# A change to a kernel

A Trainium2 kernel in raw Bass. Each change is traced through the code before it is run; then its result is given, and at the end why.

## The inputs

From the reference program:

~~~python
D_MODEL = 1024
BATCH = 1
SEQ = 2048
DEPTH = 1
N_MIXERS = 4
EPS = 1e-6
Q_BLOCK = 128
CHUNK = 64
ML_HEADS = 8
ML_DV = D_MODEL // ML_HEADS
ML_DQK = D_MODEL // (2 * ML_HEADS)
SB_HEADS = 16
SB_DH = D_MODEL // SB_HEADS
FX_HEADS = 16
FX_DH = D_MODEL // FX_HEADS
GLA_HEADS = 4
GLA_DK = D_MODEL // (2 * GLA_HEADS)
GLA_DV = D_MODEL // GLA_HEADS
GLA_RANK = 16
GLA_TAU = 16.0
D_FF = ((8 * D_MODEL + 3 * 256 - 1) // (3 * 256)) * 256
ML_IN = 2 * ML_HEADS * ML_DQK + 2 * ML_HEADS * ML_DV + 2 * ML_HEADS
SB_IN = 3 * SB_HEADS * SB_DH
FX_IN = 4 * FX_HEADS * FX_DH + FX_HEADS
GLA_IN = 2 * GLA_HEADS * GLA_DK + 2 * GLA_HEADS * GLA_DV + GLA_RANK
kernel_name = 'hybrid_mlstm_stickbreak_fox_gla_trunk'
_drawn_inputs = setup_inputs
def setup_inputs(seed: int = 0) -> dict:
    key = jax.random.key(seed)
    keys = jax.random.split(key, 26)
    f32 = jnp.float32
    def nrm(i, shape, scale):
        return jax.random.normal(keys[i], shape, f32) * scale
    n_ml = len(range(0, DEPTH, N_MIXERS))
    n_sb = len(range(1, DEPTH, N_MIXERS))
    n_fx = len(range(2, DEPTH, N_MIXERS))
    n_gla = len(range(3, DEPTH, N_MIXERS))
    d = D_MODEL
    ml_b_if = jnp.concatenate([
        jnp.broadcast_to(nrm(10, (n_ml, ML_HEADS), 0.1), (n_ml, ML_HEADS)),
        jnp.linspace(3.0, 6.0, ML_HEADS, dtype=f32)[None, :] + nrm(11, (n_ml, ML_HEADS), 0.1)], axis=-1)
    return {
        'x': nrm(0, (BATCH, SEQ, d), 1.0),
        'mix_norm_g': 1.0 + nrm(1, (DEPTH, d), 0.05),
        'ffn_norm_g': 1.0 + nrm(2, (DEPTH, d), 0.05),
        'ffn_w_gate': nrm(3, (DEPTH, d, D_FF), d ** -0.5),
        'ffn_w_up': nrm(4, (DEPTH, d, D_FF), d ** -0.5),
        'ffn_w_down': nrm(5, (DEPTH, D_FF, d), D_FF ** -0.5),
        'ml_w_in': nrm(6, (n_ml, d, ML_IN), d ** -0.5),
        'ml_b_if': ml_b_if,
        'ml_norm_g': 1.0 + nrm(7, (n_ml, ML_HEADS * ML_DV), 0.05),
        'ml_w_out': nrm(8, (n_ml, ML_HEADS * ML_DV, d), (ML_HEADS * ML_DV) ** -0.5),
        'sb_w_in': nrm(9, (n_sb, d, SB_IN), d ** -0.5),
        'sb_w_out': nrm(12, (n_sb, SB_HEADS * SB_DH, d), (SB_HEADS * SB_DH) ** -0.5),
        'fx_w_in': nrm(13, (n_fx, d, FX_IN), d ** -0.5),
        'fx_b_f': jnp.linspace(2.0, 5.0, FX_HEADS, dtype=f32)[None, :] + nrm(14, (n_fx, FX_HEADS), 0.1),
        'fx_q_norm_g': 1.0 + nrm(15, (n_fx, FX_DH), 0.05),
        'fx_k_norm_g': 1.0 + nrm(16, (n_fx, FX_DH), 0.05),
        'fx_w_out': nrm(17, (n_fx, FX_HEADS * FX_DH, d), (FX_HEADS * FX_DH) ** -0.5),
        'gla_w_in': nrm(18, (n_gla, d, GLA_IN), d ** -0.5),
        'gla_w_gate_up': nrm(19, (n_gla, GLA_RANK, GLA_HEADS * GLA_DK), GLA_RANK ** -0.5),
        'gla_b_gate': nrm(20, (n_gla, GLA_HEADS * GLA_DK), 0.1),
        'gla_norm_g': 1.0 + nrm(21, (n_gla, GLA_HEADS * GLA_DV), 0.05),
        'gla_w_out': nrm(22, (n_gla, GLA_HEADS * GLA_DV, d), (GLA_HEADS * GLA_DV) ** -0.5),
    }
def setup_inputs(seed=0):
    import zlib
    import numpy as np
    out = dict(_drawn_inputs(seed))
    spreads = {}
    factors = {}
    for name, (base, spread) in spreads.items():
        noise = np.random.default_rng([zlib.crc32(name.encode()), seed]).standard_normal(out[name].shape)
        drawn = base * np.exp(spread * noise) if base else spread * noise
        out[name] = jnp.asarray(drawn.astype(out[name].dtype))
    for name, factor in factors.items():
        out[name] = (out[name] * factor).astype(out[name].dtype)
    return out
~~~

## The kernel

This version passes the check below. Parts that the changes do not touch are left out, as marked.

~~~python
from contextlib import ExitStack
import concourse.bass as bass
from concourse import mybir
F32 = mybir.dt.float32
F32R = mybir.dt.float32r
BF16 = mybir.dt.bfloat16
ALU = mybir.AluOpType
ACT = mybir.ActivationFunctionType
AX_X = mybir.AxisListType.X
P = 128
D = 1024
SEQ = 2048
HEADS = 8
# ... lines 14 to 18 left out
HALVES = 2
TOK = SEQ // HALVES
TILES = TOK // P
NB = 512
TBS = TOK // NB
VW = DV + 1
BLOCKS = 24
GROUPS = FF // (2 * P)
# ... lines 27 to 31 left out
PG = BLOCKS // 2
PU = 7 * PG
# ... lines 34 to 38 left out
OP_UNITS = 16
# ... lines 40 to 58 left out
def down_load_of(kind, n):
    return next(i for i, (k, a, b, _) in enumerate(DOWN_LOADS) if k == kind and a <= n < b)
def unit_at(g, q):
    if g < 2:
        return 2 * g + q if q < 2 else 4 + g if q == 2 else 3 + 4 * g + q
    if g == PG - 1 and q > 4:
        return 7 * g + 11 - q
    return 7 * g + q
def unit_of(n):
    return next((g, q) for g in range(PG) for q in range(7) if unit_at(g, q) == n)
def act_at(h, g, i):
    n = (2 * i - 1 + g if i < 3 else 2 + 2 * g + i) if g < 2 else 4 * g + i
    return h * 4 * PG + n
def dve_at(h, g, i):
    n = (g + 1 if i == 1 else 2 * g + i + 1) if g < 2 else 3 * g + i
    return h * 3 * PG + n
def sum_at(h, g, i):
    n = (2 * g + i if i < 3 else 2 * i - 1 + g) if g < 2 else 4 * g + i
    return h * 4 * PG + n
OUT_ORDER = ([(0, 0), (1, 0)] + [pair for c in range(3, 8) for pair in ((c - 3, 1), (c - 1, 0))]
             + [(5, 1), (6, 1), (7, 0), (7, 1)])
def out_at(h, c, jj):
    return h * 16 + OUT_ORDER.index((c, jj)) + 1
def made_of(i, part=0):
    return i if i < 4 else 4 + 3 * (i - 4) + part
def mlstm_layer(nc, x, mix_norm_g, ffn_norm_g, w_gate, w_up, w_down, w_in, b_if, norm_g, w_out, out):
# ... lines 85 to 91 left out
    with ExitStack() as ctx:
# ... lines 93 to 96 left out
        def region(nbytes):
            at = top[0]
            top[0] += -(-nbytes // 32) * 32
            return at
        def place(name, at, shape, dt):
            return nc.alloc_sbuf_tensor_at(name, shape, dt, offset=at)
# ... lines 103 to 107 left out
        KB = 1024
        r_u = region(64 * KB)
        r_v = region(TILES * HEADS * VW * 4)
        r_q = region(32 * KB + 512)
        r_a = region(16 * KB)
        r_b = region(16 * KB)
        r_c = region(28 * KB + HEADS * VW * 4)
        u_hi = place("u_hi", r_u, [P, TBS, KD, NB], F32R)
        u_lo = place("u_lo", r_u + 32 * KB, [P, TBS, KD, NB], F32R)
        t23_op = place("t23_op", r_c, [P, 2, 2, 4, NB], F32R)
        t4_op = place("t4_op", r_v, [P, 4, 2, 4, P], F32R)
        x_at = [r_q + 16 * KB, r_a, r_a + 4 * KB, r_a + 8 * KB, r_q + 20 * KB, r_q + 24 * KB, r_q + 28 * KB,
                r_v + 28 * KB]
        x_in = [place(f"x_in{i}", at, [P, D], F32) for i, at in enumerate(x_at)]
        gain1 = place("gain1", r_q + 12 * KB, [P, D], F32)
        t_rows0 = [place(f"t_rows0_{i}", r_u + (16 + 2 * i) * KB, [P, NB], F32) for i in range(3)]
        raw_first = place("raw_first", r_c + 24 * KB, [P, KD, 2 * P], F32)
        pring_at = [r_a + 12 * KB, r_q + 8 * KB, r_b + 8 * KB, r_q, r_q + 4 * KB, r_q + 12 * KB]
        pring = [place(f"pring{i}", at, [P, 2, NB], F32R) for i, at in enumerate(pring_at)]
        raw = [place(f"raw{s}", at, [P, KD, 2 * P], F32) for s, at in enumerate((r_b, r_v + 16 * KB))]
        pkept = [[place(f"pkept{s}_{i}", r_q + at * KB, [P, NB], F32) for i, at in enumerate(ats)]
                 for s, ats in enumerate(((20, 22, 16, 18), (24, 26, 28, 30)))]
        if_w = place("if_w", r_b + 12 * KB, [P, KD, P], F32R)
        cols = place("cols", r_a + 8 * KB, [P, TOK], F32)
        t0, t1, t2, t3 = [place(f"t{i}", r_v + (24 + 2 * i) * KB, [HEADS, NB], F32) for i in range(4)]
        t4 = place("t4", r_b + 12 * KB, [HEADS, NB], F32)
        qkc = [place(f"qkc{s}", at, [P, 8, P], F32) for s, at in enumerate((r_c, r_c + 20 * KB))]
# ... lines 135 to 137 left out
        wq = [place(f"wq{s}", r_a + (4 + 2 * s) * KB, [P, 4, P], F32) for s in range(2)]
        dmat = place("dmat", r_c + 12 * KB, [P, HEADS, P], F32)
        hrow = place("hrow", r_c + 16 * KB, [P, HEADS, DV], F32)
        kw = place("kw", r_c + 24 * KB, [P, HEADS, DQK], F32)
        qw = place("qw", r_c + 26 * KB, [P, 4, P], F32)
        num = place("num", r_c + 28 * KB, [P, HEADS, VW], F32)
        hg_at = [r_q, r_q + 8 * KB, r_q + 24 * KB + 512]
        hg_hi = [place(f"hg_hi{s}", at, [P, KD, P], F32R) for s, at in enumerate(hg_at)]
        hg_lo = [place(f"hg_lo{s}", at + 4 * KB, [P, KD, P], F32R) for s, at in enumerate(hg_at)]
        wo = [[place(f"wo{jj}_{part}", r_u + 16 * KB * jj + 32 * KB * part, [P, KD, NB], F32R) for part in range(2)]
              for jj in range(2)]
        wo_raw = [place(f"wo_raw{s}", r_b + 8 * KB * s, [P, 4, NB], F32) for s in range(2)]
        res = place("res", r_v, [P, TILES, D], F32)
        gain2 = place("gain2", r_a + 8 * KB, [P, D], F32)
        xn2 = [place(f"xn2_{s}", r_a + 4 * KB * s, [P, D], F32) for s in range(2)]
        raw_f = [[place(f"raw_f{f}{s}", (r_b if f == 0 else r_q + 24 * KB) + 4 * KB * s, [P, KD, P], F32)
                  for s in range(2)] for f in range(2)]
        ring_at = [r_b + 8 * KB, r_b + 12 * KB, r_a + 12 * KB, r_q, r_q + 4 * KB, r_q + 8 * KB, r_q + 12 * KB]
        ring = [place(f"ring{i}", at, [P, 2, NB], F32R) for i, at in enumerate(ring_at)]
        kept_at = [[r_v + (16 + 2 * i) * KB for i in range(7)],
                   [r_q + (16 + 2 * i) * KB for i in range(4)] + [r_a + 2 * KB * i for i in range(3)]]
        kept = [[place(f"kept{b}_{i}", at, [P, NB], F32) for i, at in enumerate(kept_at[b])] for b in range(2)]
        g_in = [place(f"g_in{i}", r_b + 2 * KB * i, [P, NB], F32) for i in range(4)]
        def blocks(name, *runs):
            ats = [at + 2 * KB * i for at, n in runs for i in range(n)]
            return [place(f"{name}_{n}", at, [P, NB], F32) for n, at in enumerate(ats)]
# ... lines 164 to 168 left out
        colt = small("colt", [P, TILES, 72])
        ident = small("ident", [P, P])
        mask = small("mask", [P, P])
        negb = [place("negb0", r_a, [P, HEADS, P], F32), small("negb1", [P, HEADS, P])]
        not_first = small("not_first", [HEADS, NB], BF16)
# ... lines 174 to 177 left out
        m_prev = small("m_prev", [HEADS, TILES])
        nm_end = small("nm_end", [HEADS, TILES])
# ... lines 180 to 185 left out
        t2_home = [place(f"t2_home{p}", r_v + 4 * p * KB, [P, NB], F32) for p in range(1, 4)]
        t2_first = [t_rows0[1]] + [place(f"t2_first{i}", r_u + at * KB, [P, NB], F32) for i, at in
                                   enumerate((22, 48, 50))]
        t2_second = [place(f"t2_second{i}", r_q + (16 + 2 * i) * KB, [P, NB], F32) for i in range(4)]
        ps = ctx.enter_context(nc.psum_tensor("ps", [P, 8, NB], F32))
        ops_hbm = nc.dram_tensor("ops_hbm", [HALVES, 7, GROUPS, P, NB], F32, kind="Internal").ap()
        h_hbm = nc.dram_tensor("h_hbm", [SEQ // P, P, D], F32, kind="Internal").ap()
        rows_hbm = nc.dram_tensor("rows_hbm", [HALVES, 2, TILES, HEADS * P], F32, kind="Internal").ap()
        proj_hbm = nc.dram_tensor("proj_hbm", [HALVES, 3, TILES, P, 8, P], F32, kind="Internal").ap()
# ... lines 195 to 203 left out
        negb_loaded = [sem(f"negb_loaded{s}") for s in range(2)]
# ... lines 205 to 215 left out
        h_stored = [sem(f"h_stored{i}") for i in range(TILES)]
# ... lines 217 to 242 left out
        p_fed = sem("p_fed")
        p_act = sem("p_act")
# ... lines 245 to 260 left out
        state_done = sem("state_done")
# ... lines 262 to 273 left out
        wolo_done = sem("wolo_done")
# ... lines 275 to 352 left out
        def t_rows(stage, p):
# ... lines 354 to 358 left out
            return early[:, 0:NB], t2r[:, :], early[:, NB:D]
# ... lines 360 to 379 left out
        def _(sp):
# ... lines 381 to 384 left out
            def load_x(h, i):
                slot, _ = x_slot(h, i)
                sp.dma_start(x_in[slot][:, :], x_rows[h * TILES + i]).then_inc(x_loaded[slot], 16)
            def load_gain1():
                sp.dma_start(gain1[:, :], mix_norm_g[0:1, :].partition_broadcast(P)).then_inc(gain_loaded, 16)
# ... lines 390 to 395 left out
            def store_last(h):
                for a, i in enumerate(range(4, TILES)):
                    sp.wait_ge(added, past(h * 16 + 12 + a + 1))
                    sp.dma_start(out_rows[h * TILES + i, :, 0:NB], res[:, i, 0:NB]).then_inc(last_stored, 16)
            for h in range(HALVES):
# ... lines 401 to 420 left out
                load_raw(1)
                for g in range(2, PG):
                    sp.wait_ge(p_lo_done, h * PU + unit_at(g - 2, 6) + 1)
                    load_raw(g)
                def load_qkc(c):
                    if c >= 2:
                        sp.wait_ge(qw_done, h * 8 + c - 1)
# ... lines 428 to 441 stand in the diff
                            .then_inc(wq_loaded[s], 16)
                def load_vtc(c):
                    if c >= 1:
                        sp.wait_ge(v_turned, h * 8 + c)
                    sp.dma_start(vtc[:, :, :], proj_hbm[h, 1, c]).then_inc(vtc_loaded, 16)
                def load_og(c):
                    if c >= 2:
                        sp.wait_ge(hglo_done, h * 8 + c - 1)
                    sp.dma_start(og[c % 2][:, :, :], proj_hbm[h, 2, c]).then_inc(og_loaded[c % 2], 16)
                def load_wo(jj, s):
                    if jj:
                        sp.wait_ge(wolo_done, h * 16 + 4 * s + 4)
                    sp.dma_start(wo_raw[s][:, :, :], w_out_k[:, 4 * s:4 * s + 4, NB * jj:NB * jj + NB])\
# ... lines 455 to 462 stand in the diff
                sp.wait_ge(p_stored[1], h * 368 + 256)
                sp.wait_ge(p_fed, h * PU + unit_at(11, 1) + 1)
# ... lines 465 to 491 stand in the diff
                load_feed(0, 0, 0)
                load_feed(0, 0, 1)
                sp.wait_ge(outp_done, out_at(h, 5, 1))
                load_feed(0, 1, 0)
                load_feed(0, 1, 1)
                with sp.Fori(1, GROUPS) as n:
                    for f in range(2):
# ... lines 499 to 501 left out
                def load_down(i):
                    kind, a, b, _ = DOWN_LOADS[i]
                    cols_ = slice(NB, 2 * NB) if kind[2] == "2" else slice(0, NB)
# ... lines 505 to 512 left out
                for i, (_, _, _, after) in enumerate(DOWN_LOADS):
# ... lines 514 to 523 left out
                for e in range(4, NE):
# ... lines 525 to 529 left out
                    for i, at in LOAD_AT.items():
                        if at == e:
# ... lines 532 to 548 left out
        def _(pool):
# ... lines 550 to 563 left out
            def sum_t3(stage, p):
                late = rows_of(stage, 4 + p)
                pool.wait_ge(t_made, stage * 8 + 2 * p + 1)
                nc.gpsimd.tensor_tensor(late[:, 0:NB], late[:, NB:D], late[:, 0:NB], ALU.subtract)\
                    .then_inc(t_made_pool, 1)
            def sum_t4(stage, p):
# ... lines 570 to 572 left out
                nc.gpsimd.tensor_tensor(t4r, early[:, NB:D], t2r, ALU.subtract).then_inc(t_made_pool, 1)
# ... lines 574 to 576 left out
            for h in range(HALVES):
                st = 2 * h
                if h:
                    pool.wait_ge(p_lo_done, h * PU + 2)
# ... lines 581 to 600 left out
                def store_block(g, k):
# ... lines 602 to 604 left out
                    pool.dma_start(proj_hbm[h, kind, 4 * t:4 * t + 4, :, j, :].rearrange("c p n -> p c n"),
                                   pkept[g % 2][k][:, :].rearrange("p (c n) -> p c n", n=P))\
                        .then_inc(p_last_stored if (g, k) == (PG - 1, 1) else p_stored[g % 2], 16)
                def store_rows(t):
                    for kind, tile in ((0, t4), (1, t2)):
                        if kind == 0:
                            pool.wait_ge(gate_dve, (2 * h + t) * 12 + 10)
                        else:
                            pool.wait_ge(gate_act, (2 * h + t) * 5 + 4)
                        pool.sem_inc(pool_passed, 1)
                        pool.dma_start(rows_hbm[h, kind, 4 * t:4 * t + 4, :].rearrange("c (p n) -> p c n", n=P),
                                       tile[:, :].rearrange("p (c n) -> p c n", n=P)).then_inc(rows_stored, 16)
                def load_res(q):
                    pool.sem_inc(pool_passed, 1)
                    pool.dma_start(res[:, 2 * q:2 * q + 2, :],
                                   x_rows[bass.ds(h * TILES + 2 * q, 2)].rearrange("t p d -> p t d"))\
                        .then_inc(res_loaded[q], 16)
                for g in range(PG):
                    if g in O_GROUPS:
                        done = h * 16 + 4 * (g - 8)
                        pool.wait_ge(o_gated, done + 1)
                        store_block(g, 0)
                        if g == PG - 1:
                            pool.wait_ge(p_stored[0], h * 384 + 384)
# ... lines 629 to 631 left out
                        for i, k in enumerate((1, 3) if g < PG - 1 else (3, 1)):
                            if g == PG - 1 and k == 1:
                                pool.wait_ge(p_stored[1], h * 368 + 368)
                                nc.gpsimd.memset(v1[1][:, :, DV:VW], 1.0).then_inc(ones_set, 1)
                                pool.wait_ge(p_fed, h * PU + PU - 1)
                                load_res(0)
# ... lines 638 to 647 left out
                        store_block(g, 3)
                    if g in (1, 4):
                        store_rows(0 if g == 1 else 1)
                pool.wait_ge(p_fed, h * PU + PU)
                def store_h(i):
                    pool.wait_ge(res_added, out_at(h, i, 1))
                    pool.sem_inc(pool_passed, 1)
                    pool.dma_start(h_hbm[h * TILES + i], res[:, i, :]).then_inc(h_stored[i], 16)
# ... lines 656 to 664 stand in the diff
                sum_late(st + 1, 1)
                sum_late(st + 1, 2)
                store_h(7)
                sum_late(st + 1, 3)
                def store_group(n, b, is_second=False):
                    base = h * (14 * GROUPS) + n * 14
                    for kind, kept_in, after in (("P1", 1, 3), ("P4", 5, 6), ("P5", 2, 10), ("P6", 0, 11), ("P7", 4, 12),
                                                 ("P2", 6, 13), ("P3", 3, 14)):
# ... lines 673 to 679 left out
                for q in range(4):
                    pool.wait_ge(drained, past(h * NE + RES_AT[q]))
                    pool.sem_inc(pool_passed, 1)
                    pool.dma_start(res[:, 2 * q:2 * q + 2, :],
                                   h_hbm[bass.ds(h * TILES + 2 * q, 2)].rearrange("t p d -> p t d"))\
                        .then_inc(res_loaded[q], 16)
                def store_out(first, half, after, rows=2):
                    cols_ = slice(half * NB, half * NB + NB)
                    for a, i in enumerate(range(first, first + 4, rows)):
                        pool.wait_ge(added, past(h * 16 + after + a + 1))
                        pool.sem_inc(pool_passed, 1)
                        pool.dma_start(out_rows[bass.ds(h * TILES + i, rows), :, cols_].rearrange("t p d -> p t d"),
# ... lines 692 to 698 left out
        def _(act):
# ... lines 700 to 707 left out
            def norm1_sum(h, i):
                slot, count = x_slot(h, i)
                act.wait_ge(x_loaded[slot], count)
                n = 2 * h * TILES + i
# ... lines 712 to 717 left out
            def proj_hi(h, n):
# ... lines 719 to 725 left out
                if n >= PRING:
                    act.wait_ge(p_fed, h * PU + n - PRING + 1)
# ... lines 728 to 733 left out
            for h in range(HALVES):
# ... lines 735 to 740 left out
                def gate_part(t, step):
                    g, a = (2 * h + t) * 12, (2 * h + t) * 5
                    now = slice(t * NB, t * NB + NB)
# ... lines 744 to 761 left out
                def keep_unit(g, q):
                    k = pkept[g % 2]
                    x_bank, v_bank = 2 * (g % 3), 2 * (g % 3) + 1
                    if q in (0, 2, 3, 6):
                        act.wait_ge(p_fed, h * PU + unit_at(g, q) + 1)
# ... lines 767 to 804 left out
                else:
# ... lines 806 to 812 left out
                    act.wait_ge(p_lo_done, h * PU + 4)
# ... lines 814 to 826 left out
                act.wait_ge(xn_done, st * TILES + TILES)
# ... lines 828 to 839 left out
                def sigmoid(g, i, k):
                    step = h * 28 + 7 * (g - 8) + 2 * i - (1 if g == PG - 1 and i == 3 else 0)
# ... lines 842 to 846 left out
                        nc.scalar.activation(tile, tile, ACT.Ln, bias=1.0).then_inc(o_step, 1)
                        act.wait_ge(o_step, step + 2)
                    else:
                        act.wait_ge(p_act, act_at(h, g, 4))
                        nc.scalar.activation(tile, tile, ACT.Ln, bias=1.0).then_inc(o_step, 1)
                        act.wait_ge(o_step, step + 1)
                    nc.scalar.activation(tile, tile, ACT.Exp, scale=-1.0).then_inc(o_gated, 1)
                def split_out(jj, k):
# ... lines 855 to 860 stand in the diff
                    act.wait_ge(v_turned, h * 8 + c + 1)
                    if c == 0:
                        act.wait_ge(p_stored[0], h * 384 + 384)
                    elif c == 1:
                        act.wait_ge(p_stored[1], h * 368 + 368)
                    else:
                        act.wait_ge(n_done, h * 8 + c - 1)
                    nc.scalar.copy(v1[c % 2][:, :, 0:DV], banks(v_bank(c), 2)
                                   .rearrange("p (k t) -> p k t", k=HEADS)).then_inc(v_kept, 1)
                def decay_matrix(c, first=0, last_=HEADS):
                    act.wait_ge(darg_done, h * 8 + c + 1)
                    for i in range(first, last_):
                        nc.scalar.activation(dmat[:, i, :], negb[c % 2][:, i, :], ACT.Exp, bias=colt[:, c, i:i + 1])\
                            .then_inc(dmat_done, 1)
                for n in range(2, PU):
                    g, q = unit_of(n)
                    if (g, q) == (PG - 1, 5):
                        continue
                    if n == 5:
                        keep_unit(*unit_of(6))
                    if n > 6:
                        keep_unit(g, q)
# ... lines 883 to 905 stand in the diff
                        if g < PG - 1 and q == 5:
                            sigmoid(g, 1, 2)
                        if g < PG - 1 and q == 6:
                            sigmoid(g, 2, 1)
                            sigmoid(g, 3, 3)
                    if n == GATE_NEXT_ACT:
                        gate_part(1, 0)
# ... lines 913 to 917 left out
                    act.wait_ge(post_step, h * 88 + c * 11 + 7)
                    nc.scalar.activation(hv[:, 6, :], hv[:, 5, :], ACT.Ln).then_inc(hln_done, 1)
                    act.wait_ge(hln_done, h * 8 + c + 1)
                    nc.scalar.activation(hv[:, 7, :], hv[:, 6, :], ACT.Exp, scale=-0.5).then_inc(hrs_done, 1)
                def keep_num(c):
                    act.wait_ge(n_done, h * 8 + c + 1)
                    if c:
# ... lines 925 to 931 stand in the diff
                    if c:
                        act.wait_ge(h_turned, h * 8 + c)
                    nc.scalar.activation(hrow[:, :, :], num[:, :, 0:DV], ACT.Square).then_inc(sq_done, 1)
                def hg_high(c):
                    act.wait_ge(hg_done, h * 8 + c + 1)
                    if c == 2:
                        act.wait_ge(p_last_stored, h * 16 + 16)
                    if c >= 3:
                        act.wait_ge(outp_done, out_at(h, c - 3, 1))
                    nc.scalar.copy(hg_hi[c % 3][:, :, :], og[c % 2][:, :, :]).then_inc(hghi_done, 1)
                def norm2_sum(i):
                    n = (st + 1) * TILES + i
                    act.wait_ge(res_added, out_at(h, i, 1))
                    if i >= 2:
                        act.wait_ge(xn_done, n - 1)
                    norm_sum(n, res[:, i, :], junk[:, :])
# ... lines 948 to 960 stand in the diff
                    squares(c)
                    if c == 0:
                        decay_matrix(1, 0, 4)
                    if c + 1 < TILES:
                        keep_v(c + 1)
                    head_rstd(c)
# ... lines 967 to 974 stand in the diff
                        act.wait_ge(raw_f_loaded[0][s], h * (16 * GROUPS) + n * 16 + 16)
                    elif q >= 12:
                        act.wait_ge(raw_f_loaded[1][s], h * (16 * GROUPS) + n * 16 + 16)
                    else:
                        act.wait_ge(w_summed, h * (8 * GROUPS) + n * 8 + {4: 2, 5: 4, 6: 2, 7: 4, 8: 7, 9: 8, 10: 8,
                                                                          11: 8}[q])
                    if q >= RING or not (isinstance(n, int) and n == 0):
# ... lines 982 to 1030 left out
                def feed_kept(n, q, b, is_second):
                    x0 = 2 if b == 0 else 4
                    at = h * (14 * GROUPS) + n * 14
# ... lines 1034 to 1049 left out
                    if q == 3:
                        act.wait_ge(kept_dve, at + 1)
# ... lines 1052 to 1057 left out
                    if q == 9:
                        act.wait_ge(kept_dve, at + 4)
                        nc.scalar.activation(kept[b][4][:, :], kept[b][4][:, :], ACT.Silu).then_inc(kept_act, 1)
                    if q == 11:
                        act.wait_ge(kept_dve, at + 7)
# ... lines 1063 to 1088 left out
        def _(dve):
# ... lines 1090 to 1106 left out
            def norm1_rows(h, i):
# ... lines 1108 to 1111 left out
                norm_rows(2 * h * TILES + i, x[:, :], gain1[:, :], x[:, :])
            def sum_early(stage, p):
                early, late = rows_of(stage, p), rows_of(stage, 4 + p)
                t1r, t2r, _ = t_rows(stage, p)
                dve.wait_ge(xn_done, stage * TILES + 4 + p + 1)
                if stage % 2 or p:
                    dve.wait_ge(turned, stage * OP_UNITS + p + 1)
                nc.vector.tensor_tensor(t1r, late[:, 0:NB], early[:, 0:NB], ALU.subtract).then_inc(t_made, 1)
                dve.wait_ge(t_made, stage * 8 + 2 * p + 1)
                nc.vector.tensor_tensor(t2r, late[:, NB:D], t1r, ALU.subtract).then_inc(t_made, 1)
# ... lines 1122 to 1125 left out
            def proj_lo(h, n):
                g, q = unit_of(n)
                dve.wait_ge(p_hi_done, h * PU + n + 1)
# ... lines 1129 to 1134 left out
            def proj_sums(h, g, step):
                w = raw[g % 2]
                lower, upper, first, second = slice(0, 4), slice(4, 8), slice(0, P), slice(P, 2 * P)
                if step == 0:
# ... lines 1139 to 1141 left out
                    if g >= 2:
                        dve.wait_ge(p_lo_done, h * PU + unit_at(g, 0) + 1)
# ... lines 1144 to 1146 left out
                if step == 1:
                    if g >= 2:
                        dve.wait_ge(p_lo_done, h * PU + unit_at(g, 1) + 1)
# ... lines 1150 to 1152 left out
                if step == 2:
                    dve.wait_ge(p_lo_done, h * PU + unit_at(g, 3) + 1)
                    nc.vector.tensor_tensor(w[:, lower, second], w[:, upper, second], w[:, lower, first], ALU.subtract)\
                        .then_inc(p_summed, 1)
            def add_product(h, i):
# ... lines 1158 to 1160 left out
                for j in range(4) if i == 6 else (0, 2):
# ... lines 1162 to 1168 left out
                    rows = res[:, first + j:first + j + n, half * NB:half * NB + NB]
                    nc.vector.tensor_tensor(rows, ps[:, bank + j:bank + j + n, :], rows, ALU.add).then_inc(added, 1)
            start_at_one(dve, ea_lo_done, e_lo_done, added)
            for h in range(HALVES):
# ... lines 1173 to 1182 left out
                def gate_part(t, step):
                    g, a = (2 * h + t) * 12, (2 * h + t) * 5
                    now = slice(t * NB, t * NB + NB)
# ... lines 1186 to 1223 left out
                    if step == 6:
# ... lines 1225 to 1230 left out
                        nc.vector.tensor_copy(m_end[:, 0:1], t3[:, NB - 1:NB])
# ... lines 1232 to 1241 left out
                def add_unit(g, q):
                    k = pkept[g % 2]
                    x_bank, v_bank = 2 * (g % 3), 2 * (g % 3) + 1
                    kept_, bank, after = {1: (0, v_bank, 1), 4: (2, x_bank, 3), 5: (1, v_bank, 2)}[q]
                    dve.wait_ge(p_fed, h * PU + unit_at(g, q) + 1)
                    dve.wait_ge(p_act, act_at(h, g, after))
                    nc.vector.tensor_tensor(k[kept_][:, :], banks(bank), k[kept_][:, :], ALU.add).then_inc(p_dve, 1)
                if h == 0:
# ... lines 1250 to 1270 left out
                    add_unit(0, 1)
# ... lines 1272 to 1278 left out
                    add_unit(1, 1)
                    proj_sums(0, 1, 0)
                    op_lo(0, 9)
                else:
# ... lines 1283 to 1290 left out
                    add_unit(0, 1)
# ... lines 1292 to 1294 left out
                    add_unit(1, 1)
# ... lines 1296 to 1314 left out
                def split_out(jj, k):
                    dve.wait_ge(wohi_done, h * 16 + 8 * jj + k + 1)
                    nc.vector.scalar_tensor_tensor(out=wo[jj][1][:, k, :], in0=wo_raw[k // 4][:, k % 4, :],
                                                   scalar=head_g[:, k:k + 1], in1=wo[jj][0][:, k, :].bitcast(F32),
                                                   op0=ALU.mult, op1=ALU.subtract).then_inc(wolo_done, 1)
                def mask_rows(c):
                    dve.wait_ge(negb_loaded[c % 2], h * 64 + 16 * (c // 2) + 16)
                    nc.vector.tensor_tensor(negb[c % 2][:, :, :], negb[c % 2][:, :, :],
                                            mask[:, :].unsqueeze(1).broadcast_to([P, HEADS, P]), ALU.add)\
                        .then_inc(darg_done, 1)
                for n in range(2, PU):
                    g, q = unit_of(n)
                    if n >= 6 and q in (1, 4, 5) and (g, q) != (PG - 1, 5):
                        add_unit(g, q)
                    if n + PRING < PU:
# ... lines 1330 to 1332 left out
                            proj_sums(h, g, 0)
                        if q == 1:
                            proj_sums(h, g, 1)
                        if q == 3:
                            proj_sums(h, g, 2)
                    if n in GATE_NEXT_DVE:
                        gate_part(1, GATE_NEXT_DVE.index(n))
                    for t in range(2):
# ... lines 1341 to 1356 stand in the diff
                                              ps[:, 6:8, :].rearrange("p b (c n) -> p (b c) n", n=P)[:, :, 0:72])\
                            .then_inc(colt_kept, 1)
                def weigh_queries(c):
                    dve.wait_ge(wq_loaded[c % 2], h * 128 + 32 * (c // 2) + 32)
                    dve.wait_ge(qkc_loaded[c % 2], h * 64 + 16 * (c // 2) + 16)
                    nc.vector.tensor_tensor(qw[:, :, :], wq[c % 2][:, :, :], qkc[c % 2][:, 0:4, :], ALU.mult)\
                        .then_inc(qw_done, 1)
                def weigh_keys(c):
# ... lines 1365 to 1374 left out
                def gate_heads(c):
                    dve.wait_ge(h_turned, h * 8 + c + 1)
                    dve.wait_ge(og_loaded[c % 2], h * 64 + 16 * (c // 2) + 16)
                    nc.vector.tensor_tensor(og[c % 2][:, :, :], banks(4, 2).rearrange("p (k t) -> p k t", k=KD),
                                            og[c % 2][:, :, :], ALU.mult).then_inc(hg_done, 1)
# ... lines 1380 to 1383 left out
                def update_state(c):
                    dve.wait_ge(n_done, h * 8 + c + 1)
                    for g in range(4):
                        nc.vector.scalar_tensor_tensor(out=state[:, g, :], in0=state[:, g, :],
                                                       scalar=wq[c % 2][:, g, P - 1:P],
                                                       in1=ps[:, 2 + g // 2, (g % 2) * VW:(g % 2) * VW + VW],
                                                       op0=ALU.mult, op1=ALU.add).then_inc(state_done, 1)
# ... lines 1391 to 1425 left out
                def add_out(c, jj):
                    dve.wait_ge(res_loaded[c // 2], h * 32 + 16)
                    dve.wait_ge(outp_done, out_at(h, c, jj))
                    now = slice(jj * NB, jj * NB + NB)
                    nc.vector.tensor_tensor(res[:, c, now], banks(jj), res[:, c, now], ALU.add).then_inc(res_added, 1)
                def norm2_rows(i):
                    if i == 0:
                        dve.wait_ge(gain_loaded, h * 32 + 32)
                        dve.sem_inc(dve_passed, 1)
                    if i < 6:
                        dve.wait_ge(h_stored[i], h * 16 + 16)
                    norm_rows((st + 1) * TILES + i, res[:, i, :], gain2[:, :], rows_of(st + 1, i)[:, :] if i >= 6
                              else res[:, i, :])
                for c in range(TILES):
# ... lines 1440 to 1472 stand in the diff
                    f0, f1 = raw_f[0][s], raw_f[1][s]
                    lower, upper = slice(0, 4), slice(4, 8)
                    at = h * (8 * GROUPS) + n * 8
                    if q in (2, 3):
                        dve.wait_ge(raw_f_loaded[1][s], h * (16 * GROUPS) + n * 16 + 16)
                        nc.vector.tensor_tensor(f1[:, lower, :], f1[:, lower, :], f1[:, upper, :], ALU.add)\
                            .then_inc(w_summed, 1)
                        dve.wait_ge(w_lo_done, h * NF + n * 14 + (s + 1))
                        dve.wait_ge(w_summed, at + 2 * s + 1)
                        nc.vector.tensor_tensor(f0[:, lower, :], f1[:, lower, :], f0[:, lower, :], ALU.subtract)\
                            .then_inc(w_summed, 1)
                    if q in (4, 5):
                        dve.wait_ge(w_lo_done, h * NF + n * 14 + (s + 3))
                        dve.wait_ge(w_summed, at + 2 * s + 2)
# ... lines 1487 to 1504 left out
                gate_heads(7)
# ... lines 1506 to 1568 left out
                def feed_added(n, q, b):
# ... lines 1570 to 1572 left out
                    at = h * (14 * GROUPS) + n * 14
# ... lines 1574 to 1578 left out
                    def times(up, gate, after_act, after):
                        dve.wait_ge(kept_act, act_at + after_act)
                        dve.wait_ge(kept_dve, at + after)
# ... lines 1582 to 1594 left out
                    if q == 11:
                        into(3, v0 + 1, 5)
                        times(3, 2, 9, 8)
                        dve.wait_ge(kept_dve, at + 9)
                        nc.vector.tensor_tensor(k[2][:, :], k[3][:, :], k[5][:, :], ALU.add).then_inc(kept_dve, 1)
                        dve.wait_ge(kept_dve, at + 10)
                        nc.vector.tensor_tensor(k[0][:, :], k[2][:, :], k[1][:, :], ALU.subtract).then_inc(kept_dve, 1)
                        dve.wait_ge(kept_dve, at + 11)
                        nc.vector.tensor_tensor(k[4][:, :], k[5][:, :], k[0][:, :], ALU.subtract).then_inc(kept_dve, 1)
                    if q == 13:
                        dve.wait_ge(kept_act, act_at + 10)
                        nc.vector.tensor_tensor(k[6][:, :], banks(x0 + 1), k[6][:, :], ALU.mult).then_inc(kept_dve, 1)
                        dve.wait_ge(kept_dve, at + 13)
# ... lines 1608 to 1635 left out
        def _(pe):
            def three_passes(out_, steps, first=True, last_=True):
                n = len(steps)
                for k, (wh, wl, mh, ml) in enumerate(steps):
# ... lines 1640 to 1647 left out
            def turn_unit(stage, n):
                bank = unit_bank(stage, n)
                at = stage * OP_UNITS
                if n >= 6 or (stage == 0 and n >= 2):
                    pe.wait_ge(op_lo_done, at + n - 1)
                elif n >= 4:
                    pe.wait_ge(op_lo_done, at + n - 2)
                elif stage % 2 and n == 3:
                    pe.wait_ge(op_lo_done, at + 1)
                elif stage == 2 and n >= 2:
                    pe.wait_ge(op_lo_done, at + n - 1)
                if n < 4:
                    pe.wait_ge(xn_done, stage * TILES + n + 1)
                    rows = rows_of(stage, n)
                    turn_four(rows[:, 0:NB], bank)
                    turn_four(rows[:, NB:D], bank + 1).then_inc(turned, 1)
# ... lines 1664 to 1668 left out
                if part == "A":
                    pe.wait_ge(t_made, made + 1)
                    turn_four(t1r, bank)
                    last = turn_four(rows[:, NB:D], bank + 1)
                elif part == "B":
# ... lines 1674 to 1676 left out
                    last = turn_four(rows[:, 0:NB], bank + 1)
# ... lines 1678 to 1691 left out
            for h in range(HALVES):
                st = 2 * h
                def project(n, k0=0, k1=4):
# ... lines 1695 to 1697 left out
                    if k0 == 0:
                        pe.wait_ge(p_lo_done, h * PU + n + 1)
# ... lines 1700 to 1723 left out
                    if k1 == 4:
                        last.then_inc(p_fed, 1)
                def gates(t, first=0, last_=24):
# ... lines 1727 to 1732 left out
                    for i, (k, m) in list(enumerate(steps))[first:last_]:
# ... lines 1734 to 1802 left out
                def turn_keys(c):
                    if c:
                        pe.wait_ge(state_done, h * 32 + c * 4)
# ... lines 1806 to 1822 left out
                def first_chunk_beside():
# ... lines 1824 to 1826 left out
                    pe.wait_ge(p_act, act_at(h, PG - 2, 4))
                    pe.wait_ge(p_dve, dve_at(h, PG - 2, 3))
                    turn_keys(0)
                for n in range(6, PU - 2):
                    if n == unit_at(0, 6):
                        pe.wait_ge(op_lo_done, st * OP_UNITS + OP_UNITS)
                    project(n)
                    if n == PU - 3:
                        first_chunk_beside()
                    if n == COLT_AT:
                        pe.wait_ge(gate_act, (2 * h + 2) * 5)
                        pe.wait_ge(gate_dve, (2 * h + 2) * 12)
                        for c in range(TILES):
# ... lines 1840 to 1872 left out
                def out_tile(c, jj, k0, k1):
                    if k0 == 0:
                        pe.wait_ge(hglo_done, h * 8 + c + 1)
                        if c:
                            pe.wait_ge(res_added, out_at(h, c - 1, jj))
                    pe.wait_ge(wolo_done, h * 16 + 8 * jj + (4 if k1 <= 4 else 8))
                    last = three_passes(banks(jj), [(hg_hi[c % 3][:, k, :], hg_lo[c % 3][:, k, :], wo[jj][0][:, k, :],
                                                     wo[jj][1][:, k, :]) for k in range(k0, k1)], k0 == 0, k1 == KD)
                    if k1 == KD:
                        last.then_inc(outp_done, 1)
                project(PU - 2, 0, 2)
                scores(0)
                project(PU - 2, 2, 4)
                state_sums(0)
                outputs(0)
                project(PU - 1, 0, 2)
                turn_keys(1)
                turn_v(1)
                project(PU - 1, 2, 4)
                scores(1)
                pe.wait_ge(p_act, h * 4 * PG + 4 * PG)
                pe.wait_ge(p_dve, h * 3 * PG + 3 * PG)
                for c in range(1, TILES):
# ... lines 1896 to 1906 left out
                    if c + 1 < TILES:
# ... lines 1908 to 1911 left out
                pe.wait_ge(state_done, h * 32 + 32)
# ... lines 1913 to 1923 left out
                def feed(n, q, b, k0=0, k1=4):
# ... lines 1925 to 1929 left out
                    at = h * (14 * GROUPS) + n * 14
                    if kind == "P6":
                        pe.wait_ge(kept_act, act_at + 1 + s)
                    if kind == "P5":
                        pe.wait_ge(kept_dve, at + 1 + s)
# ... lines 1935 to 1938 left out
                    if kind == "P4":
                        pe.wait_ge(kept_dve, at + 4 + s)
# ... lines 1941 to 2008 left out
def kernel(**inputs):
# ... lines 2010 to 2019 left out
    for i, (shape, dtype) in enumerate(_OUTS):
# ... lines 2021 to 2026 left out
~~~

## The check

Each version is built for the chip and then run in the instruction-level simulator with its race detector on. The run must end, and the outputs must be finite and agree with the reference within bounds. A version can fail by a data race, a semaphore race, a deadlock, NaN or inf, wrong values, a read of memory that it has not written, or a refusal by the build. The simulator fills memory that was never written with NaN and refuses most reads of bytes that still belong to an earlier tile.

## Change 1, to the kernel above

~~~diff
--- before.py
+++ after.py
@@ -428,14 +428,17 @@
                         sp.wait_ge(s_done, h * 8 + c - 1)
                         sp.wait_ge(k_turned, h * 8 + c - 1)
                     sp.dma_start(qkc[c % 2][:, :, :], proj_hbm[h, 0, c]).then_inc(qkc_loaded[c % 2], 16)
-                def load_rows(c):
+                def load_negb(c):
                     s = c % 2
                     if c >= 2:
                         sp.wait_ge(dmat_done, h * 64 + 8 * (c - 1))
+                    sp.dma_start(negb[s][:, :, :].rearrange("p i t -> p (i t)"),
+                                 rows_hbm[h, 0, c:c + 1, :].partition_broadcast(P)).then_inc(negb_loaded[s], 16)
+                def load_wq(c):
+                    s = c % 2
+                    if c >= 2:
                         sp.wait_ge(qw_done, h * 8 + c - 1)
                         sp.wait_ge(state_done, h * 32 + 4 * (c - 1))
-                    sp.dma_start(negb[s][:, :, :].rearrange("p i t -> p (i t)"),
-                                 rows_hbm[h, 0, c:c + 1, :].partition_broadcast(P)).then_inc(negb_loaded[s], 16)
                     for a in range(2):
                         rows = rows_hbm[h, 1, c, :].rearrange("(g a n) -> a g n", a=2, n=P)
                         sp.dma_start(wq[s][64 * a:64 * a + 64, :, :], rows[a].partition_broadcast(64))\
@@ -455,8 +458,10 @@
                         .then_inc(wo_loaded[s], 16)
                 sp.wait_ge(turned, st * OP_UNITS + OP_UNITS)
                 sp.wait_ge(rows_stored, h * 64 + 64)
-                load_rows(0)
-                load_rows(1)
+                for c in range(2):
+                    load_negb(c)
+                    load_wq(c)
+                load_wo(0, 1)
                 sp.wait_ge(p_lo_done, h * PU + unit_at(10, 6) + 1)
                 load_wo(0, 0)
                 sp.wait_ge(p_stored[0], h * 384 + 256)
@@ -465,27 +470,32 @@
                 load_vtc(0)
                 sp.wait_ge(p_fed, h * PU + unit_at(11, 2) + 1)
                 load_qkc(0)
-                sp.wait_ge(p_fed, h * PU + unit_at(11, 3) + 1)
-                load_wo(0, 1)
+                load_wo(1, 0)
                 sp.wait_ge(p_fed, h * PU + unit_at(11, 4) + 1)
                 load_qkc(1)
                 load_vtc(1)
+                load_wo(1, 1)
+                load_qkc(2)
+                load_negb(2)
                 sp.wait_ge(p_stored[0], h * 384 + 384)
                 sp.wait_ge(p_stored[1], h * 368 + 368)
                 load_og(0)
                 load_vtc(2)
-                load_qkc(2)
-                load_rows(2)
+                load_wq(2)
                 load_og(1)
-                load_wo(1, 0)
+                load_qkc(3)
+                load_negb(3)
+                load_og(2)
+                load_vtc(3)
+                load_wq(3)
                 sp.wait_ge(colt_turned, h + 1)
                 sp.dma_start(gain2[:, :], ffn_norm_g[0:1, :].partition_broadcast(P)).then_inc(gain_loaded, 16)
-                load_wo(1, 1)
-                load_og(2)
+                load_og(3)
                 sp.wait_ge(p_last_stored, h * 16 + 16)
-                for c in range(3, TILES):
+                for c in range(4, TILES):
                     load_qkc(c)
-                    load_rows(c)
+                    load_negb(c)
+                    load_wq(c)
                     load_vtc(c)
                     load_og(c)
                 sp.wait_ge(wolo_done, h * 16 + 16)
@@ -656,9 +666,9 @@
                 for c in range(TILES):
                     if c >= 3:
                         store_h(c - 3)
-                    if 1 <= c < 4:
+                    if 2 <= c < 5:
                         pool.wait_ge(num_kept, h * 16 + c * 2 + 2)
-                        load_res(c)
+                        load_res(c - 1)
                 store_h(5)
                 sum_late(st + 1, 0)
                 store_h(6)
@@ -855,6 +865,7 @@
                     s = k // 4
                     if k % 4 == 0:
                         act.wait_ge(wo_loaded[s], h * 32 + 16 * (jj + 1))
+                        act.wait_ge(p_fed, h * PU + unit_at(PG - 1, (0, 1, 3, 5)[2 * jj + s]) + 1)
                     nc.scalar.activation(wo[jj][0][:, k, :], wo_raw[s][:, k % 4, :], ACT.Copy,
                                          scale=head_g[:, k:k + 1]).then_inc(wohi_done, 1)
                 def keep_v(c):
@@ -883,23 +894,24 @@
                     if n + PRING < PU:
                         proj_hi(h, n + PRING)
                     if g == PG - 1:
+                        if q == 1:
+                            for k in range(4):
+                                split_out(0, k)
                         if q == 2:
-                            split_out(0, 0)
-                            split_out(0, 1)
+                            split_out(0, 4)
+                            split_out(0, 5)
                         if q == 3:
-                            split_out(0, 2)
-                            split_out(0, 3)
+                            split_out(0, 6)
+                            split_out(0, 7)
                         if q == 4:
                             act.wait_ge(colt_kept, h + 1)
                             keep_v(0)
                             decay_matrix(0)
                             sigmoid(g, 1, 2)
-                            split_out(0, 4)
-                            split_out(0, 5)
+                            split_out(1, 0)
+                            split_out(1, 1)
                         if q == 6:
                             sigmoid(g, 2, 3)
-                            split_out(0, 6)
-                            split_out(0, 7)
                     if g in O_GROUPS:
                         if q == 2:
                             sigmoid(g, 0, 0)
@@ -925,7 +937,6 @@
                         act.wait_ge(h_done, h * 8 + c)
                     nc.scalar.copy(num[:, :, :].rearrange("p (g a) n -> p a g n", a=2)[:, :, 0:3, :],
                                    ps[:, 6:8, 0:3 * VW].rearrange("p a (g n) -> p a g n", g=3)).then_inc(num_kept, 1)
-                    act.wait_ge(state_done, h * 32 + c * 4 + 4)
                     nc.scalar.copy(num[:, 6:8, :], ps[:, 2:4, 2 * VW:3 * VW]).then_inc(num_kept, 1)
                 def squares(c):
                     act.wait_ge(num_kept, h * 16 + c * 2 + 2)
@@ -948,13 +959,14 @@
                 for c in range(TILES):
                     if c > 1:
                         decay_matrix(c)
+                    if c == 2:
+                        split_out(1, 4)
+                        split_out(1, 5)
                     if c:
                         hg_high(c - 1)
                     if c == 1:
-                        act.wait_ge(p_fed, h * PU + PU)
-                    if c == 2:
-                        split_out(1, 4)
-                        split_out(1, 5)
+                        split_out(1, 2)
+                        split_out(1, 3)
                     if c >= 3:
                         norm2_sum(c - 3)
                     keep_num(c)
@@ -967,8 +979,9 @@
                     if c == 0:
                         decay_matrix(1, 4, HEADS)
                         sigmoid(PG - 1, 3, 1)
-                    for k in ((), range(0, 4), range(6, 8))[c] if c < 3 else ():
-                        split_out(1, k)
+                    if c == 2:
+                        split_out(1, 6)
+                        split_out(1, 7)
                 def feed_hi(n, q):
                     s, slot = q % 2, q % RING
                     if q < 4:
@@ -1341,16 +1354,18 @@
                         for step in range(2, 9):
                             if n == GATE_DVE[step] + GATE_NEXT * t:
                                 gate_part(t, step)
-                    if n == unit_at(PG - 1, 0):
+                    if n == unit_at(PG - 2, 6):
                         mask_rows(0)
-                    if n == unit_at(PG - 1, 2):
                         mask_rows(1)
+                    if n == unit_at(PG - 1, 1):
+                        for k in range(4):
+                            split_out(0, k)
                     if n == unit_at(PG - 1, 3):
-                        split_out(0, 0)
-                        split_out(0, 1)
+                        split_out(0, 4)
+                        split_out(0, 5)
                     if n == unit_at(PG - 1, 4):
-                        split_out(0, 2)
-                        split_out(0, 3)
+                        split_out(0, 6)
+                        split_out(0, 7)
                     if n == COLT_AT + 2:
                         dve.wait_ge(colt_turned, h + 1)
                         nc.vector.tensor_copy(colt[:, :, :],
@@ -1440,33 +1455,39 @@
                     if c != 1:
                         weigh_queries(c)
                     weigh_keys(c)
+                    if c == 1:
+                        weigh_queries(c)
                     weigh_scores(c)
+                    if c == 0:
+                        split_out(1, 0)
+                        split_out(1, 1)
+                    if c:
+                        gate_heads(c - 1)
+                    if c == 1:
+                        mask_rows(2)
                     if c == 2:
                         split_out(1, 3)
-                    if c == 0:
-                        for k in range(4, 8):
-                            split_out(0, k)
-                    if c:
-                        gate_heads(c - 1)
                     if c >= 3:
                         add_out(c - 3, 1)
                     if c:
                         hg_low(c - 1)
-                        if c + 1 < TILES:
-                            mask_rows(c + 1)
+                    if 2 <= c < TILES - 1:
+                        mask_rows(c + 1)
                     update_state(c)
                     head_scale_a(c)
                     if c == 0:
-                        weigh_queries(1)
+                        add_unit(PG - 1, 5)
+                    if c == 1:
+                        split_out(1, 2)
+                    if c == 2:
+                        split_out(1, 4)
                     head_scale_b(c)
-                    if c == 0:
-                        add_unit(PG - 1, 5)
                     if c >= 3:
                         norm2_rows(c - 3)
                     if c:
                         add_out(c - 1, 0)
-                    if c in (1, 2):
-                        for k in range(4 * c - 4, 4 * c - (c == 1)):
+                    if c == 2:
+                        for k in range(5, 8):
                             split_out(1, k)
                 def feed_sums(n, q):
                     s = q % 2
~~~

### Trace

1. The diff, in order.
- SP: `load_rows` becomes `load_negb` (waits `dmat_done`) and `load_wq` (waits `qw_done`, `state_done`).
- SP prologue: `load_wo(0, 1)`, which writes `wo_raw[1]`, moves up to just after `rows_stored`. `load_wo(1, 0)`, `load_wo(1, 1)`, `load_qkc(2..3)`, `load_negb(2..3)` and `load_og(2..3)` also move up. The final loop starts at 4.
- Pool: `load_res(c - 1)` runs for c = 2..4, waiting on `num_kept`.
- ACT `split_out`: a new `p_fed` wait. Its calls move to units q = 1..4 of group 11 and to c = 1, 2.
- ACT `keep_num`: the `state_done` wait before the read of banks 2 and 3 is removed.
- ACT: the `p_fed` wait at c == 1 is removed.
- DVE: both `mask_rows` move to unit (10,6); `split_out`, `weigh_queries(1)`, `mask_rows(2)` and `add_unit(PG - 1, 5)` move.

2. The split of `load_rows`. For c = 2, `load_negb` waits for `dmat_done >= h*64+8`, which is all eight exponentials of `decay_matrix(0)` reading `negb[0]`. `load_wq(2)` waits for `qw_done >= h*8+1` and `state_done >= h*32+4`, which are the two visible readers of `wq[0]`. Each half keeps the waits for its own buffer, so this closes.

3. What does `load_wo(0, 1)` overwrite? `wo_raw[s]` sits at `r_b + 8 * KB * s` with shape `[P, 4, NB]` F32. That is 4*512*4 = 8192 bytes per partition, so `wo_raw[1]` covers r_b+8 KB to r_b+16 KB. Three other names live there: `if_w` and `t4` at r_b+12 KB, and `pring[2]`, the third entry of `pring_at`, at r_b+8 KB with 2*512*4 = 4 KB. So the first half of `wo_raw[1]` is exactly `pring[2]`.

4. When is `t4` finished? `store_rows` reads `t4` and `t2` by DMA, for t = 0 at g == 1 and t = 1 at g == 4. Four stores of 16 make 64, so `rows_stored >= h*64+64` covers `t4`. That wait stands before the new place. It says nothing about `pring[2]`.

5. When is `pring[2]` finished? The list has six entries, and ACT's `proj_hi` waits `p_fed, h * PU + n - PRING + 1` when `n >= PRING`, the recycling test of a ring. The exact index line is left out. With six slots in turn, slot 2 serves units 2, 8, ..., 74, 80. `unit_at(11, 3)` = 77+3 = 80, and the old line before `load_wo(0, 1)` was `sp.wait_ge(p_fed, h * PU + unit_at(11, 3) + 1)`, which is p_fed >= 81. That is the PE read of the last unit in slot 2. The old wait matches the ring, and the diff removes it.

6. Do other waits replace it? On SP before the new issue stand `turned >= st*16+16`, `rows_stored >= 64`, and the waits of the raw loads. The last of those, at g = 11, is `p_lo_done >= h*84 + unit_at(9, 6) + 1` = 70, so units 0..69 have been split. Units 74 and 80 still have to be written to `pring[2]` by ACT and DVE and read by PE. `load_wo` itself waits only `if jj:`, and jj = 0 here.

7. Does the producer side wait for the DMA? `proj_hi(h, 74)` and `proj_hi(h, 80)` wait for weights and for `p_fed` (69 and 75 for these units). The first ACT wait on `wo_loaded[1]` is in `split_out(0, 4)`, at n = 79. By then `proj_hi(80)` was already issued, at n = 74. So the DMA write of `wo_raw[1]` and the accesses to `pring[2]` for units 74 and 80 have no order either way. The new `p_fed` wait inside `split_out` delays only the reader of `wo_raw`, not the DMA that fills it. If the DMA lands before ACT writes unit 80, the raw output weights are clobbered; if after, the projection operand is.

8. `load_wo(0, 0)` for comparison: `wo_raw[0]` shares r_b..r_b+8 KB with `raw[0]`, and the wait `p_lo_done` for unit (10,6) still precedes it. That is closed; only s = 1 lost its guard.

9. `keep_num` without `state_done`. ACT copies `ps[:, 2:4, 2 * VW:3 * VW]` after `n_done >= h*8+c+1`. DVE's `update_state(c)` starts on the same `n_done` count and reads `ps[:, 2 + g // 2, ...]`, banks 2 and 3 again, columns 0..2*VW. The columns are disjoint but the banks and all quadrants are the same. Is it closed by queue order? ACT's preceding waits (`hg_done`, `h_done`, `res_added`) concern earlier chunks. For c = 0 ACT issues the bank 6-7 copy and then this one, while DVE runs four reads with no link. The Trainium skill's page on PSUM states that ScalarE and VectorE accesses to one bank and quadrant collide even when both are reads and the columns are disjoint. This is a second unordered pair.

10. Deadlock in the reordered SP queue? `load_wo(1, 0)` needs `wolo_done >= h*16+4`, from DVE at unit (11,1), after ACT's four copies at q == 1. Those wait for `p_fed >= h*84+78`, unit 77. `load_wo(1, 1)` needs 8, reached at unit (11,4). `load_negb(2)` needs `decay_matrix(0)`, also at q == 4. `load_qkc(3)` needs qw_done 2, which `weigh_queries(1)` gives at c = 1, and `wq[1]` was loaded early. `load_wq(3)` needs state_done 8, from `update_state(1)`. No cycle appears in the printed lines.

11. The new `p_fed` waits in `split_out` are units 77, 78, 80 and, for (1, 1), `unit_at(11, 5)` = 83. Unit 83 is fed before chunk 2, where `split_out(1, 4)` runs, so progress holds. `add_unit(PG - 1, 5)` waits for the same unit, and PE's `turn_keys(1)` before the end of unit 83 needs state_done 4, which precedes it on DVE.

12. Pool: `load_res(1)` at c = 2 precedes `add_out(2, 0)` at c = 3, and `load_res(3)` at c = 4 precedes `add_out(6, 0)`. No cycle is seen.

13. Ranking: the DMA into `wo_raw[1]` over live `pring[2]` comes first, already in half 0 and on every schedule, since the order is absent whatever the timing. The shared reads of banks 2 and 3 come later, in chunk 0. Both are unordered accesses to the same memory, and a race detector should report the first before any values are compared. The forecast is a data race.

Verdict before the run: it fails with a data race (chance of passing: 4 in 100).

### Result

The version failed with a data race.

~~~text
RaceCondition: Single-core race (core 0)
READ(pring2_68) without proper synchronization with prior op WRITE(wo_raw1_114) that updates wo_loaded1 to 16, but this READ only waited on wo_loaded1 >= 0. The prior op is SDMA packets on HWDGE queue of SP (qSPDynamicHW) engines 0,1,2,3,4,5,6,7,8,9,10,11,12,13,14,15 (#30 on engine 0).
Prior Instruction I-264 :  SP DMACopy out=[dt.float32@wo_raw1_114_set:[[2048, 128], [512, 4], [1, 512]]] in=[dt.float32@in_ml_w_out_dram_set+524288:[[1024, 128], [131072, 4], [1, 512]]] queue=qSPDynamicHW mode=Copy oob_is_err=True cce_op=AluOpType.bypass single_packet=False ant_dge_precooked=True  update:S[wo_loaded1]+=16
Current Instruction I-11114 :  PE Matmult wait:S[p_act]>=39 out=[dt.float32@ps_set+512:[[4096, 128], [1, 512]]] in=[dt.float32r@u_lo_50_set+6144:[[8192, 128], [1, 512]], dt.float32r@pring2_68_set:[[1024, 128], [1, 128]]] start_tensor_calc=False stop_tensor_calc=False tile_size=(128, 128) tile_position=(0, 0) 
~~~

## Trying a fix

Steps 3 to 7 found it: `wo_raw1_114` is the early `load_wo(0, 1)`, `pring2_68` is `pring[2]`; the PE read counts no `wo_loaded1`. The load needs `p_fed` for unit (11, 3) again. Step 9's shared banks 2 and 3 need `state_done` back.

~~~diff
--- before.py
+++ after.py
@@ -462,5 +462,4 @@
                     load_negb(c)
                     load_wq(c)
-                load_wo(0, 1)
                 sp.wait_ge(p_lo_done, h * PU + unit_at(10, 6) + 1)
                 load_wo(0, 0)
@@ -471,4 +470,6 @@
                 sp.wait_ge(p_fed, h * PU + unit_at(11, 2) + 1)
                 load_qkc(0)
+                sp.wait_ge(p_fed, h * PU + unit_at(11, 3) + 1)
+                load_wo(0, 1)
                 load_wo(1, 0)
                 sp.wait_ge(p_fed, h * PU + unit_at(11, 4) + 1)
@@ -938,4 +939,5 @@
                     nc.scalar.copy(num[:, :, :].rearrange("p (g a) n -> p a g n", a=2)[:, :, 0:3, :],
                                    ps[:, 6:8, 0:3 * VW].rearrange("p a (g n) -> p a g n", g=3)).then_inc(num_kept, 1)
+                    act.wait_ge(state_done, h * 32 + c * 4 + 4)
                     nc.scalar.copy(num[:, 6:8, :], ps[:, 2:4, 2 * VW:3 * VW]).then_inc(num_kept, 1)
                 def squares(c):
~~~

The load now follows the last PE read of `pring[2]`, unit 80. ACT reaches `split_out(0, 4)` at unit 79, having issued `proj_hi` for unit 80 at 74, so no cycle shows. `update_state(c)` needs nothing that ACT issues after `keep_num(c)`. The risk left is an earlier `split_out` over `u_hi` and `u_lo`, whose readers are in left-out lines, or another moved load. Chance of passing: 66 in 100.

The patched version passed the check.

The pass confirms that this order satisfies the check; the patched version was not run on a chip. It cures the overlap but gives up the early issue of `load_wo(0, 1)`. `load_wo(1, 0)`, queued behind it, now also waits for unit 80, which `wo_raw[0]` does not need. That unit 80 is slot 2's last, and the forecast's 74, rest on left-out lines. No run tested the `state_done` hunk alone.

## Why change 1 failed

Unless the slot's later writers wait until the DMA's data has been read, a DMA may overwrite a ring slot only after PE has read the slot's last unit; the overlap comes from the offsets in the code. Before the change, `p_fed` >= 81 in half 0 protected slot 2. The `p_lo_done` >= 70 left in front shows that units up to 69 are split, not that PE has read the slot's units 68, 74 and 80. On a chip, too, nothing in the printed code orders the DMA bytes against the operand, so wrong sums or wrong output weights can result (not run).

The trace in hindsight. The trace's forecast was right. Steps 3, 5 and 6 decided it: overlap, ring slot, removed wait. Step 3 says "Three other names live there", but `ring[0]` and `ring[1]` are placed there too, making five in the printed lines. Steps 6 and 7 list only units 74 and 80. That omits unit 68, which is split at `p_lo_done` 70 but not known to be read by PE, and which is likely the reported one: bank 1, slot 2, `p_act>=39`. Step 7's last sentence is too strong: a DMA that lands after PE has read unit 80 clobbers no operand. Slot numbering rested on a left-out line; the reported read fits it. Step 9's second fault is absent from the patched version, which restores the `state_done` wait. The skill's PSUM page supports that hazard, but the failing run stopped earlier, so whether the checker reports it is not known. The race does not test step 10's deadlock reasoning.

To carry over. When a DMA load is hoisted, list every name placed on its destination bytes. For each name whose use must come before the load, require that something, such as a wait, an explicit drain or a chain of waits, still orders the load after its last access. A count showing that the operand was produced does not show that PE has read it.
